# A change to a kernel

A Trainium2 kernel in Tile. Each change is traced through the code before it is run; then its result is given, and at the end why.

## The inputs

From the reference program:

~~~python
D_MODEL = 1024
BATCH = 1
SEQ = 1024
DEPTH = 2
CTX_LEN = 256
GRID_W = 64
D_MIX = D_MODEL
D_SSD = D_MIX // 2
SSD_HEAD_DIM = 64
SSD_HEADS = D_SSD // SSD_HEAD_DIM
SSD_GROUPS = 2
SSD_HPG = SSD_HEADS // SSD_GROUPS
SSD_STATE = 128
SSD_CONV = 3
SSD_CHUNK = 128
D_S5 = D_MIX - D_SSD
S5_CH = 16
S5_GROUPS = D_S5 // S5_CH
S5_STATE = 64
FFN_CONV = 3
D_FF = 2816
XBC_DIM = D_SSD + 2 * SSD_GROUPS * SSD_STATE
D_PROJ = D_SSD + XBC_DIM + 2 * SSD_HEADS + D_S5
NORM_EPS = 1e-6
kernel_name = 'hybrid_bidir_ssd_s5_flow_block'
~~~

The reference program's inputs, by name, type and shape:

~~~text
x: float32 [1, 1024, 1024]
c: float32 [1, 1024]
ctx: float32 [1, 256, 1024]
c_ctx: float32 [1024]
w_ada: float32 [2, 1024, 6144]
b_ada: float32 [2, 6144]
g_pre_mix: float32 [2, 1024]
g_post_mix: float32 [2, 1024]
g_pre_ffn: float32 [2, 1024]
g_post_ffn: float32 [2, 1024]
w_in: float32 [2, 1024, 2064]
ssd_conv_w: float32 [2, 3, 1024]
ssd_conv_b: float32 [2, 1024]
ssd_dt_bias: float32 [2, 2, 8]
ssd_a_log: float32 [2, 2, 8]
ssd_d: float32 [2, 8]
ssd_norm_g: float32 [2, 512]
s5_a_re: float32 [2, 2, 32, 64]
s5_a_im: float32 [2, 2, 32, 64]
s5_log_dt: float32 [2, 2, 32]
s5_b_re: float32 [2, 32, 64, 16]
s5_b_im: float32 [2, 32, 64, 16]
s5_c_re: float32 [2, 32, 16, 64]
s5_c_im: float32 [2, 32, 16, 64]
s5_d: float32 [2, 512]
s5_glu_w: float32 [2, 512, 512]
s5_glu_b: float32 [2, 512]
w_out: float32 [2, 1024, 1024]
ffn_w_up: float32 [2, 1024, 5632]
ffn_conv_w: float32 [2, 3, 5632]
ffn_conv_b: float32 [2, 5632]
ffn_w_down: float32 [2, 2816, 1024]
~~~

## The kernel

This version passes the check below. Parts that the changes do not touch are left out, as marked.

~~~python
import math
from contextlib import ExitStack
import concourse.bass as bass
import concourse.tile as tile
from concourse import mybir
from concourse._compat import with_exitstack
F32 = mybir.dt.float32
F32R = mybir.dt.float32r
I32 = mybir.dt.int32
AF = mybir.ActivationFunctionType
OP = mybir.AluOpType
AX = mybir.AxisListType
P = 128
D = 1024
KT = D // P
SEQ = 1024
CTX = 256
TOK = SEQ + CTX
DEPTH = 2
NCH = TOK // P
NG = 32
GP = 16
NS = 64
CH = 16
T8 = 8
GAP = 2
CA = TOK // 8 + GAP
EPS = 1e-6
MAGIC = 12582912.0
HB = 640
# ... lines 31 to 37 left out
        self.kern, self.eng, self.last = kern, eng, None
# ... lines 39 to 47 left out
class Kern:
# ... lines 49 to 51 left out
        self.pe, self.sp = Queue(self, tc.nc.tensor), Queue(self, tc.nc.sync)
        self.bg, self.fg, self.late, self.flags, self.fgn, self.ytb = [], [], [], set(), 1, 2
    def pools(self):
        tc, ctx = self.tc, self.ctx
        self.const = ctx.enter_context(tc.tile_pool(name="const", bufs=1))
        self.par = ctx.enter_context(tc.tile_pool(name="par", bufs=2))
# ... lines 58 to 62 left out
        self.dram = ctx.enter_context(tc.tile_pool(name="dram", bufs=1, space=bass.MemoryType.DRAM))
    def pool(self, name, bufs=1, **kw):
        return self.tc.tile_pool(name=name, bufs=bufs, reuse_waits="tile", **kw)
    def tick(self, n=1):
        for _ in range(n):
            late, self.late = self.late, []
            for k, f in late:
                if k:
                    self.late.append((k - 1, f))
                else:
                    f()
            for _ in range(self.fgn):
                while self.fg and next(self.fg[0], StopIteration) is StopIteration:
                    self.fg.pop(0)
            while self.bg:
                it = self.bg.pop(0)
                if next(it, StopIteration) is not StopIteration:
                    self.bg.append(it)
                    break
    def defer(self, k, f):
        self.late.append((k, f))
    def flush(self):
        while self.late:
            k, f = self.late.pop(0)
            f()
# ... lines 88 to 98 left out
        return self.pss.tile([P, 512], F32, name=name, tag="ps")
# ... lines 100 to 184 left out
    def s5_tables(self, l, pool, pa):
# ... lines 186 to 191 left out
        dcol = pool.tile([P, 4], F32, name="dcol")
# ... lines 193 to 273 left out
        T = dict(lam=lam, wt=self.dram.tile([P, GP, 2, 2, P], F32, name=f"wt{l}"),
                 ct=self.dram.tile([P, NG, 3 * P], F32, name=f"ct{l}"))
        self.T[l] = T
        return pw, cN, bb, dcol
    def s5_powers(self, par, j, n, rev, dg, G):
# ... lines 279 to 281 left out
        return a.rearrange("p k g -> p g k").unsqueeze(3).to_broadcast([P, G, n, CH])
    def s5_tabw(self, l, T, par, pool, engs):
        nc = self.nc
        pw, cN, bb, dcol = par
        G = 2
        def put(w, gs, d):
# ... lines 288 to 292 left out
            ws = pool.tile([P, G, 2 * P], F32, name="ws")
            nc.scalar.copy(ws.rearrange("p g n -> p (g n)"), ps)
            self.defer(1, lambda: self.sp.dma_start(T["wt"][:, gs, d].rearrange("p g j n -> p g (j n)"), ws))
        for e in range(GP // G):
            for d in range(2):
# ... lines 298 to 301 left out
                bq = lambda j: bb[:, j, d, gs].unsqueeze(2).to_broadcast([P, G, 8, CH])
                self.cmul(engs[d], w[0], w[1], self.s5_powers(par, 0, 8, d == 0, dg, G),
                          self.s5_powers(par, 1, 8, d == 0, dg, G), bq(0), bq(1), m[0], m[1])
                self.defer(0, lambda w=w, gs=gs, d=d: put(w, gs, d))
                yield
    def s5_tabc(self, l, T, par, pool, engs):
        nc, v = self.nc, self.nc.vector
        pw, cN, bb, dcol = par
        ct = T["ct"]
        kk = self.dram.tile([NG, CH, 15 * CH], F32, name=f"kk{l}")
        G = 2
# ... lines 313 to 330 left out
        def fold(pk, kks, q, d):
            pkv = pk[:, :P].rearrange("p (k c) -> p k c", c=CH)
            if d == 0:
                v.tensor_copy(kks[:, 7:15], pkv)
                v.scalar_tensor_tensor(kks[:, 7], self.eye16, dcol[:, q:q + 1], kks[:, 7], op0=OP.mult, op1=OP.add)
            else:
                v.tensor_copy(kks[:, 0:7], pkv[:, 0:7])
                v.tensor_tensor(kks[:, 7], pkv[:, 7], kks[:, 7], op=OP.add)
                self.defer(1, lambda: self.sp.dma_start(dap(kk, q * P * 240, [[240, P], [1, 240]]),
                                                        kks.rearrange("p k c -> p (k c)")))
        for q in range(4):
            kks = pool.tile([P, 15, CH], F32, name="kks")
            for d in range(2):
# ... lines 344 to 348 left out
                for e in range(2):
# ... lines 350 to 354 left out
                    cq = lambda j: cN[:, j, gs].unsqueeze(2).to_broadcast([P, G, 9, CH])
# ... lines 356 to 358 left out
                    self.defer(0, lambda cc=cc, pk=pk, d=d, g0=g0, e=e: put(cc, pk, d, g0, e))
                    if e == 1:
                        self.defer(0, lambda pk=pk, kks=kks, q=q, d=d: fold(pk, kks, q, d))
                    yield
        for _ in range(4):
            yield
        for s in range(T8):
            self.sp.dma_start(ct[s * CH:(s + 1) * CH, :, 2 * P:],
                              dap(kk, (7 - s) * CH, [[240, CH], [240 * CH, NG], [1, P]]))
    def s5_load(self, m, ud, ut, pool):
        U = pool.tile([P, 8, CA], F32, name="U8", bufs=2)
        for t in range(T8):
            self.sp.dma_start(U[t * CH:(t + 1) * CH],
                                   dap(ud, (m * P * T8 + t) * CA, [[T8 * CA, CH], [CH * T8 * CA, 8], [1, CA]]))
        self.defer(3, lambda: self.sp.dma_start(ut[:, 8 * m:8 * m + 8], U))
        return U
    def s5_inputs(self, T, m, U, X, pool):
        nc = self.nc
        for g in range(4 * m, 4 * m + 4):
            W = pool.tile([P, 2, 2, P], F32, name="tabW", bufs=2)
            self.sp.dma_start(W, T["wt"][:, g])
            for d in range(2):
                ps = self.psum()
                pv = ps[:, :2 * CA].rearrange("p (j c) -> p j c", j=2)
                for j in range(2):
                    for h in range(2):
                        self.pe.matmul(pv[h * NS:(h + 1) * NS, j], W[:, d, j, h * NS:(h + 1) * NS],
                                         U[:, 2 * (g % 4) + h], start=True, stop=True, tile_position=(0, h * NS))
                nc.scalar.copy(X[:, :, d * GP + g, 1 - d:1 - d + CA], pv)
        for d in range(2):
            self.s5_pairs(T, X, d, m, False)
    def s5_pairs(self, T, X, d, m, post, pool=None):
        v = self.nc.vector
        cs, n = CA + 1, CA // 2
# ... lines 393 to 397 left out
        lam = T["lam"][:, 0, :, d * GP + 4 * m:d * GP + 4 * m + 4].unsqueeze(3)
        lm = [lam[:, 0:1].to_broadcast([P, 2, 4, n]), lam[:, 1:3].to_broadcast([P, 2, 4, n])]
        t = pool.tile([P, 2, 4, n], F32, name="sp") if post else \
            self.wp.tile([P, 2, 4, n], F32, name="sp", tag="adaw", bufs=1)
# ... lines 402 to 404 left out
    def s5_scan(self, T, X, pool):
        v = self.nc.vector
        cs = CA + 1
# ... lines 408 to 410 left out
        lam = T["lam"][:, 1].rearrange("p r (d g) -> p r d g", d=2)
        lm = lam[:, 0:1].to_broadcast([P, 2, 2, GP]), lam[:, 1:3]
        nc_ = CTX // T8
        for s in range(CA // 2 - GAP // 2):
            if s == 0:
                continue
            if s < nc_ // 2:
                cf, cb = 2 * s + 2, nc_ - 2 - 2 * s
            else:
                cf = 2 * s + GAP + 2
                cb = CA - 2 - (2 * s - nc_)
            if s == nc_ // 2:
                v.tensor_copy(X[:, :, 0:GP, nc_ + GAP], X[:, :, 0:GP, nc_])
                v.tensor_copy(X[:, :, GP:, CA], X[:, :, GP:, 0])
            cur = col(cf, cb)
            t1 = pool.tile([P, 2, 2, GP], F32, name="sc1", bufs=2)
            t2 = pool.tile([P, 2, 2, GP], F32, name="sc2", bufs=2)
            v.tensor_tensor(t1, col(cf - 2, cb + 2), lm[0], op=OP.mult)
            v.tensor_tensor(t2, col(cf - 2, cb + 2, True), lm[1], op=OP.mult)
            v.tensor_tensor(cur, cur, t1, op=OP.add)
            v.tensor_tensor(cur, cur, t2, op=OP.add)
            yield
    def s5_save(self, X, xh, d):
        tail = self.sp.tail
        for h in range(2):
            for j in range(2):
                i = self.sp.dma_start(xh[:, h, j * NS:(j + 1) * NS, d].rearrange("g n c -> n g c"),
                                      X[h * NS:(h + 1) * NS, j, d * GP:(d + 1) * GP, d:d + CA])
                self.order(i, tail)
    def s5_out(self, T, ut, xh, yd, pool, c0=0):
        nc = self.nc
        n = CA - c0
# ... lines 443 to 456 stand in the diff
            if q < 0:
                yield
                continue
            C_, K_, U_, H_ = L.pop(q)
            if q % 4 == 0:
                Y = pool.tile([P, 8, CA], F32, name="Y8")
            r = 2 * (q % 2)
            ps = self.psum()
            pv = ps[:, :2 * CA].rearrange("p (j c) -> p j c", j=2)
            for h in range(2):
                self.pe.matmul(pv[:, h, c0:], K_[:, r + h], U_[:, r + h, c0:], start=True, stop=False)
                for d in range(2):
                    self.pe.matmul(pv[:, h, c0:], C_[:, h, d], H_[:, h, d, c0:], start=False, stop=d == 1)
            r = 2 * (q % 4)
            nc.scalar.copy(Y[:, r:r + 2, c0:], pv[:, :, c0:])
            if q % 4 == 3:
                for t in range(T8):
                    self.sp.dma_start(dap(yd, ((q // 4) * P * T8 + t) * CA + c0,
                                          [[T8 * CA, CH], [CH * T8 * CA, 8], [1, n]]),
                                      Y[t * CH:(t + 1) * CH, :, c0:])
            yield
    def params(self, l, q):
        nc, I, par = self.nc, self.I, self.par
        v = nc.vector
        pr = self.prs[l] = {}
# ... lines 482 to 485 left out
        off = {}
        for nm, n in segs:
            q.dma_start(rows[r:r + n], dap(I[nm], l * n * P, [[P, n], [1, P]]))
            off[nm] = r
            r += n
        yield
        ps = self.psum()
# ... lines 493 to 495 left out
        for nm, n in segs:
            pr[nm] = cols[:, off[nm]:off[nm] + n]
# ... lines 498 to 518 left out
        pr["dt_bias"], pr["dcol"] = small[:, 0:16], small[:, 32:36]
# ... lines 520 to 525 left out
    def cond(self):
# ... lines 527 to 530 left out
        ps = self.psum()
        self.pe.transpose(ps[:, :16], rows, self.ident[:16, :16])
        self.cv = self.const.tile([P, KT, 62], F32, name="cv")
        v.memset(self.cv, 0.0)
        nc.scalar.activation(self.cv[:, :, 30:32].rearrange("p k r -> p r k"),
                             ps[:, :16].rearrange("p (r k) -> p r k", r=2), AF.Silu)
    def ada(self, l, pr, blocks, tags, ahead, gap=0):
# ... lines 538 to 543 left out
        raws, ps = {}, None
        for n in range(len(todo) + ahead):
# ... lines 546 to 551 left out
            if n >= ahead:
                i, k2 = todo[n - ahead]
                raw = raws.pop(n - ahead)
                if ps is None:
# ... lines 556 to 561 left out
            for _ in range(1 + gap):
# ... lines 563 to 566 left out
        ps = self.psum()
# ... lines 568 to 571 left out
        v.tensor_tensor(pr["ada"][:, c0:c0 + 4 * nb].rearrange("p (i j) r -> p i j r", j=4),
                        ps[:, :4 * m].rearrange("p (j i r) -> p i j r", j=4, r=2),
                        pr["b_ada"][:, c0:c0 + 4 * nb].rearrange("p (i j) -> p i j", j=4).unsqueeze(3)
                        .to_broadcast([P, nb, 4, 2]), op=OP.add)
    def modvec(self, pr, which):
        v, par = self.nc.vector, self.par
        a = pr["ada"]
        def g(nm):
            return pr[nm].unsqueeze(2).to_broadcast([P, 8, 2])
# ... lines 581 to 589 left out
        pr[which] = t
    def split(self, src, nk, n=P, eng=None):
        nc = self.nc
        raw = self.wp.tile([P, KT * P], F32, name="raw")
        hi = self.wp.tile([P, KT * P], F32R, name="whi")
        lo = self.wp.tile([P, KT * P], F32R, name="wlo")
        m = nk * n
        self.sp.last = nc.sync.dma_start(raw[:, :m].rearrange("p (k n) -> p k n", n=n), src)
# ... lines 598 to 601 left out
    def mm3(self, ps, w, a, sl, first=True, last=True):
        mm = self.nc.tensor.matmul
        whi, wlo = w
        for k, (ahi, alo) in enumerate(a):
            mm(ps, whi[:, k], ahi[:, sl], start=first and k == 0, stop=False)
            mm(ps, whi[:, k], alo[:, sl], start=False, stop=False)
            i = mm(ps, wlo[:, k], ahi[:, sl], start=False, stop=last and k == len(a) - 1)
        self.pe.last = i
    def unit(self, n, dt=F32, name="un"):
        return self.act.tile([P, UN], dt, name=name, tag="act")[:, :n]
    def stats(self, xs, n, pool, bufs=3):
# ... lines 613 to 615 left out
        nc.scalar.activation(acc, xs[0], AF.Square)
        for x in xs[1:]:
# ... lines 618 to 622 left out
        ps = self.psum()
# ... lines 624 to 626 left out
        self.rstd(rs[:, :nt], ps[:, :nt], nt, len(xs) * P)
        R = acc
        yield
        for j0 in range(0, nt, 4):
            m = min(4, nt - j0)
            ps = self.psum()
            for j in range(m):
                self.pe.matmul(ps[:, j * P:(j + 1) * P], rs[:, j0 + j:j0 + j + 1].to_broadcast([P, P]), self.ident,
                                 start=True, stop=True)
            nc.scalar.copy(R[:, j0 * P:(j0 + m) * P], ps[:, :m * P])
        return R
    def segs(self, t0, n):
        c = max(0, min(CTX - t0, n))
        return [(slice(a, b), r) for a, b, r in ((0, c, 1), (c, n, 0)) if a < b]
    def prenorm(self, xs, blk, R, A, B, out, pool):
        nc, v = self.nc, self.nc.vector
        t0, n, _ = blk
        for k in range(KT):
            t = pool.tile([P, n], F32, name="pn_t", tag="nt")
            v.tensor_tensor(t, xs[k], R, op=OP.mult)
            for sl, r in self.segs(t0, n):
                nc.scalar.activation(t[:, sl], t[:, sl], AF.Identity, bias=B[:, k, r:r + 1], scale=A[:, k, r:r + 1])
            out.append(self.split_act(t, n))
            yield
    def split_act(self, t, n):
        hi, lo = self.unit(n, F32R, "ahi"), self.unit(n, F32R, "alo")
# ... lines 653 to 655 left out
    def postnorm(self, xs, blk, G, pool, save):
        nc, v = self.nc, self.nc.vector
        t0, n, _ = blk
        R = yield from self.stats(xs, n, pool)
        for k in range(KT):
            xk = pool.tile([P, n], F32, name="xk", tag="nt")
            self.sp.dma_start(xk, self.xd[:, k, t0:t0 + n])
            v.tensor_tensor(xs[k], xs[k], R, op=OP.mult)
            for sl, r in self.segs(t0, n):
                v.scalar_tensor_tensor(xs[k][:, sl], xs[k][:, sl], G[:, k, r:r + 1], xk[:, sl], op0=OP.mult, op1=OP.add)
            if save:
                self.sp.dma_start(self.xd[:, k, t0:t0 + n], xs[k])
            yield
    def load_block(self, blk, pool):
        nc = self.nc
        t0, n, _ = blk
        xt = pool.tile([P, KT, HB], F32, name="xt", tag="big", bufs=2)
        for j in range(n // P):
            t = self.wp.tile([P, D], F32, name="tok", tag="raw" if j % 2 else "whi")
            tok = t0 + j * P
            src = dap(self.I["ctx"], tok * D, [[D, P], [1, D]]) if tok < CTX else \
                dap(self.I["x"], (tok - CTX) * D, [[D, P], [1, D]])
            self.sp.dma_start(t, src)
            for h in range(2):
# ... lines 680 to 682 left out
                nc.scalar.copy(xt[:, 4 * h:4 * h + 4, j * P:(j + 1) * P], ps.rearrange("p (k t) -> p k t", k=4))
        return [xt[:, k] for k in range(KT)]
    def save_block(self, xs, blk):
        t0, n, _ = blk
        for k in range(KT):
            self.sp.dma_start(self.xd[:, k, t0:t0 + n], xs[k])
    def store_out(self, xs, blk, pool):
        nc = self.nc
        t0, n, _ = blk
        for j in range(n // P):
            for h in range(2):
                ps = self.psum()
                for k in range(4):
                    self.pe.transpose(ps[:, k * P:(k + 1) * P], xs[4 * h + k][:, j * P:(j + 1) * P], self.ident)
                ob = pool.tile([P, 512], F32, name="ob", tag="nt")
                nc.scalar.copy(ob, ps)
                self.sp.dma_start(dap(self.out, (t0 - CTX + j * P) * D + h * 512, [[D, P], [1, 512]]), ob)
            yield
    def win(self, l, c0, n=P):
        return dap(self.I["w_in"], l * D * 2064 + c0, [[2064, P], [P * 2064, KT], [1, n]])
    def proj(self, w, H, parts):
        for b, o, n in parts:
            ps = self.psm.tile([P, 512], F32, name="mm")[:, :n]
            self.mm3(ps, w, H[b], slice(o, o + n))
            yield b, BLK0[b][0] + o, n, ps
            self.tick()
    def proj_u(self, l, H, m, parts, ud, pool, eng):
        nc = self.nc
        w = self.split(self.win(l, 1552 + m * P), KT, eng=eng)
        for b, (c0, nc_) in enumerate(((0, HB // T8 + GAP), (HB // T8 + GAP, HB // T8))):
            ub = pool.tile([P, T8, 82], F32, name="ub", tag="cv", bufs=2)[:, :, :nc_]
            if b == 0:
                nc.gpsimd.memset(ub[:, :, CTX // T8:CTX // T8 + GAP], 0.0)
            for _, t0, n, ps in self.proj(w, H, [x for x in parts if x[0] == b]):
                c = t0 // T8 + (GAP if t0 >= CTX else 0) - c0
                nc.scalar.copy(ub[:, :, c:c + n // T8], ps.rearrange("p (c t) -> p t c", t=T8))
            self.defer(0, lambda b=ub, c0=c0, n=nc_: self.sp.dma_start(ud[m * P:(m + 1) * P, :, c0:c0 + n], b))
    def proj_dt(self, l, H, parts, dtT):
        nc, g = self.nc, self.nc.gpsimd
        raw = self.wp.tile([P, KT, 16], F32, name="rawdt", tag="raw")
        self.sp.dma_start(raw, self.win(l, 1536, 16))
        dhi = self.wp.tile([P, KT, P], F32R, name="dhi", tag="whi")
        dlo = self.wp.tile([P, KT, P], F32R, name="dlo", tag="wlo")
        g.memset(dhi.bitcast(F32), 0.0)
        g.memset(dlo.bitcast(F32), 0.0)
        for d in range(2):
            s = slice(32 * d, 32 * d + 8)
            nc.scalar.copy(dhi[:, :, s], raw[:, :, 8 * d:8 * d + 8])
            g.tensor_tensor(dlo[:, :, s], raw[:, :, 8 * d:8 * d + 8], dhi[:, :, s].bitcast(F32), op=OP.subtract)
# ... lines 732 to 743 stand in the diff
        m = -(-n // -(-n // 384))
        for a in range(0, n, m):
            c = min(m, n - a)
            t = pool.tile([P, 384], F32, name="cvt", bufs=2)[:, :c]
            b = o + a
            nc.scalar.activation(t, raw[:, b:b + c], AF.Identity, bias=pr["ssd_conv_b"][:, i:i + 1], scale=w[0])
            for k in (1, 2):
                x = raw[:, b + k:b + k + c]
                if pp:
                    p = pp.tile([P, 384], F32, name="cvp")[:, :c]
                    nc.scalar.activation(p, x, AF.Copy, scale=w[k])
                    g.tensor_tensor(t, t, p, op=OP.add)
                else:
                    v.scalar_tensor_tensor(t, x, w[k], t, op0=OP.mult, op1=OP.add)
            nc.scalar.activation(t, t, AF.Silu)
            self.defer(1, lambda t=t, a=a, c=c: self.sp.dma_start(xbc[4 + i, :, tok + a:tok + a + c], t))
    def proj_conv(self, l, H, i, parts, xbc, pr, halo, pool, pp):
        nc, g = self.nc, self.nc.gpsimd
        w = self.split(self.win(l, (4 + i) * P), KT, eng=nc.gpsimd)
        o = CTX + 2
        for b in range(2):
            part = [x for x in parts if x[0] == b]
            if not part:
                continue
# ... lines 768 to 776 left out
            for _, t0, n, ps in self.proj(w, H, part):
                p0 = t0 - HB + 2 if b else (1 if t0 < CTX else o + 1 + t0 - CTX)
                nc.scalar.copy(cv[:, p0:p0 + n], ps)
            if b:
                self.conv(cv, 0, HB + 1, i, HB - 1, xbc, pr, pool, pp)
            else:
                if ctx:
                    self.conv(cv, 0, CTX, i, 0, xbc, pr, pool, pp)
                n = HB - CTX
                self.conv(cv, o, n - 1, i, CTX, xbc, pr, pool, pp)
                g.tensor_copy(halo[:, i], cv[:, o + n - 1:o + n + 1])
    def ssd_pre(self, dtT, pr, cumr, keep, pool, S):
# ... lines 789 to 791 left out
        for j0, m in ((0, 3), (3, 2)):
# ... lines 793 to 795 left out
            for h in range(2):
                pvs.append((5 * h + j0, m, ps[:, :m * P].rearrange("p (c k) -> p c k", k=P)[:, :, 64 * h:64 * h + 40]))
# ... lines 798 to 800 left out
        for c0, m, pv in pvs:
            for d in range(2):
                v.tensor_tensor(v3(x)[:, c0:c0 + m, 8 * d:8 * d + 8], pv[:, :, 32 * d:32 * d + 8],
                                pr["dt_bias"][:, None, 8 * d:8 * d + 8].to_broadcast([P, m, 8]), op=OP.add)
# ... lines 805 to 817 left out
        v.scalar_tensor_tensor(v3(dA), v3(dt), -1.0, pr["ea"][:, None, :].to_broadcast([P, NCH, 16]),
                               op0=OP.mult, op1=OP.mult)
        yield
        ps = self.psum()
# ... lines 822 to 827 left out
        ps = self.psum()
# ... lines 829 to 839 left out
        ps = self.psum()
# ... lines 841 to 850 left out
    def ssd_xe(self, xs, c, d, S, pool):
        xe = pool.tile([P, 8, 64], F32, name="xe", tag="yt", bufs=self.ytb)
        self.nc.gpsimd.tensor_tensor(xe, xs.rearrange("p (h e) -> p h e", h=8),
                                     S["te"][:, c, d].unsqueeze(2).to_broadcast([P, 8, 64]), op=OP.mult)
        return xe
    def ssd_sum(self, bt, xe):
        ps = self.psum()
# ... lines 858 to 861 left out
    def ssd_state(self, cs, S, xbc, dr, pool):
        nc = self.nc
        XB, XT, XE = {}, {}, {}
        hb = None
        for t in range(len(cs) + 3):
            if t < len(cs):
                c = cs[t]
                XB[t] = pool.tile([P, 6, P], F32, name="xb", bufs=2)
                self.sp.dma_start(XB[t], xbc[4:10, :, c * P:(c + 1) * P].rearrange("m p t -> p m t"))
            t -= 1
            if 0 <= t < len(cs):
                c, xb = cs[t], XB.pop(t)
                xt = XT[t] = pool.tile([P, 768], F32, name="xs", bufs=3)
# ... lines 875 to 877 left out
                nc.scalar.copy(xt[:, :512], ps)
# ... lines 879 to 881 left out
                nc.scalar.copy(xt[:, 512:], ps[:, :2 * P])
                if c != 2:
                    XE[t] = self.ssd_xe(xt[:, :512], c, 1, S, pool)
            t -= 1
            if 0 <= t < len(cs):
                c, xt = cs[t], XT.pop(t)
                self.sp.dma_start(dr["xt"][c], xt)
                if c != 2:
                    hb = self.ssd_chain(self.ssd_sum(xt[:, 512:], XE.pop(t)), hb, c, 1, S, pool, "hb")
                    self.defer(1, lambda c=c, hb=hb: self.sp.dma_start(dr["hb"][c], hb))
            yield
    def ssd_chain(self, cur, prev, c, d, S, pool, tag):
# ... lines 894 to 896 left out
        et = S["etot"][:, c, d].unsqueeze(2).to_broadcast([P, 8, 64])
        if prev is None:
# ... lines 899 to 901 left out
            nc.scalar.copy(t, cur)
            g.tensor_tensor(v8(h), v8(prev), et, op=OP.mult)
            g.tensor_tensor(h, h, t, op=OP.add)
        else:
            g.tensor_tensor(v8(h), v8(prev), et, op=OP.mult)
            v.tensor_tensor(h, cur, h, op=OP.add)
        return h
    def ssd_loads(self, c, dr, xbc, out, pool):
        nc = self.nc
        C = dict(c=c)
        C["xt"] = pool.tile([P, 768], F32, name="xso", bufs=3)
        self.sp.dma_start(C["xt"], dr["xt"][c])
        if out:
            C["R"] = []
            for d in range(2):
                R = pool.tile([P, 8, P], F32, name="R", bufs=5)
                self.sp.dma_start(R, dap(dr["cum"], (c * 16 + d * 8) * P, [[0, P], [P, 8], [1, P]]))
                C["R"].append(R)
            C["bc"] = pool.tile([P, 4, P], F32, name="bc", bufs=3)
            self.last = self.sp.dma_start(C["bc"], xbc[8:12, :, c * P:(c + 1) * P].rearrange("m p t -> p m t"))
        return C
    def ssd_first(self, C, hf, S, xbc, dr, pool):
        nc, v = self.nc, self.nc.vector
        c, xt = C["c"], C["xt"]
        C["hf"] = hf
# ... lines 927 to 934 stand in the diff
                self.sp.dma_start(C["hb"], dr["hb"][0 if c == NCH - 1 else c + 1])
            cb = self.psum()
            for g in range(2):
                self.pe.matmul(cb[:, g * P:(g + 1) * P], C["bc"][:, g], C["bc"][:, 2 + g], start=True, stop=True)
            C["ec"] = []
            for d, hp in ((0, C["hf"]), (1, C["hb"])):
                R = C["R"][d]
                ec = pool.tile([P, 4, P], F32, name="ec", bufs=4)
                if hp is not None:
                    for h in range(2):
                        nc.scalar.activation(ec[h * 64:(h + 1) * 64], R[h * 64:(h + 1) * 64, h::2], AF.Exp)
                for h in range(8):
                    v.scalar_tensor_tensor(R[:, h], R[:, h], S["lcum"][:, c, d, h:h + 1], self.mask[:, d],
                                             op0=OP.subtract, op1=OP.min)
                nc.scalar.activation(R, R, AF.Exp)
                C["ec"].append(ec)
        if "R" in C:
            M, E = C["R"]
            v.tensor_tensor(M, M, E, op=OP.add)
            for g in range(2):
                v.tensor_tensor(M[:, 4 * g:4 * g + 4], M[:, 4 * g:4 * g + 4],
                                cb[:, None, g * P:(g + 1) * P].to_broadcast([P, 4, P]), op=OP.mult)
# ... lines 957 to 963 stand in the diff
            self.pe.matmul(yd[o:o + 64, (h // 2) * P:(h // 2 + 1) * P], xs[:, h * 64:(h + 1) * 64], M[:, h],
# ... lines 965 to 984 stand in the diff
            if a >= e:
                continue
            sl = slice(a - tok, e - tok)
            for k in range(4):
                v.scalar_tensor_tensor(Y[b][k][:, a - t0:e - t0], yp[:, k, sl], pr["ssd_norm_g"][:, k:k + 1], R[:, sl],
                                       op0=OP.mult, op1=OP.mult)
    def s5_gate(self, l, yd, t0, segs, pieces, Y, pr):
        nc, v = self.nc, self.nc.vector
        tot = sum(n for _, n in segs)
        G, GS = [], []
        for k in range(4):
            g = self.unit(tot, name="g5")
            for o, n in segs:
                c0 = (t0 + o) // T8 + (GAP if t0 + o >= CTX else 0)
                self.sp.dma_start(g[:, o:o + n].rearrange("p (t c) -> p t c", t=T8),
                                  yd[k * P:(k + 1) * P, :, c0:c0 + n // T8])
            G.append(g)
        yield
        for k in range(4):
            nc.scalar.activation(G[k], G[k], AF.Gelu_apprx_tanh)
            GS.append(self.split_act(G[k], tot))
        yield
        for m in range(4):
            w = self.split(dap(self.I["s5_glu_w"], l * 512 * 512 + m * P, [[512, P], [P * 512, 4], [1, P]]), 4, eng=nc.gpsimd)
            s = self.unit(tot, name="sg")
            for si, o, n in pieces:
                ps = self.psm.tile([P, 512], F32, name="mm")[:, :n]
                self.mm3(ps, w, GS, slice(o, o + n))
                nc.scalar.activation(s[:, o:o + n], ps, AF.Tanh, bias=pr["hglu_b"][:, m:m + 1], scale=0.5)
                v.scalar_tensor_tensor(s[:, o:o + n], s[:, o:o + n], 1.0, G[m][:, o:o + n], op0=OP.add, op1=OP.mult)
            for o, n in segs:
                nc.scalar.activation(Y[4 + m][:, o:o + n].rearrange("p (c t) -> p c t", t=T8),
                                     s[:, o:o + n].rearrange("p (t c) -> p c t", t=T8), AF.Copy, scale=0.5)
            yield
    def wout(self, l, blk, y, new, mt):
        nc = self.nc
        a = [self.split_act(y[k], blk[1]) for k in range(KT)]
        for m in range(KT):
            w = self.split(dap(self.I["w_out"], l * D * D + m * P, [[D, P], [P * D, KT], [1, P]]), KT)
            out = new()
            mt.append(out)
# ... lines 1026 to 1030 left out
    def ffn(self, l, blk, h2, new, pr, pool, ng):
        nc, v = self.nc, self.nc.vector
        t0, n, pieces = blk
# ... lines 1034 to 1038 left out
        for i in range(ng):
            e = j + (nt - j) // (ng - i)
            groups.append(list(range(j, e)))
            j = e
        def up_tile(j):
            half = []
            for s in range(2):
                ft = s * nt + j
                w = self.split(dap(self.I["ffn_w_up"], l * D * F + ft * P, [[F, P], [P * F, KT], [1, P]]), KT, eng=nc.gpsimd if s or l else None)
                c = pool.tile([P, n], F32, name="fc", bufs=self.fcb)
                for o, m in pieces:
                    row = CTX if t0 + o < CTX else 64
# ... lines 1051 to 1053 left out
                    nc.scalar.activation(cp, ps, AF.Identity, bias=f[3][:, ft:ft + 1], scale=f[1][:, ft:ft + 1])
# ... lines 1055 to 1060 left out
                half.append(c)
                self.tick()
            nc.scalar.activation(half[0], half[0], AF.Silu)
# ... lines 1064 to 1069 left out
        for gi, grp in enumerate(groups):
# ... lines 1071 to 1076 left out
            for m in range(KT):
                w = self.split(dap(self.I["ffn_w_down"], (l * self.dff + grp[0] * P) * D + m * P,
                                   [[D, P], [P * D, len(grp)], [1, P]]), len(grp), eng=nc.gpsimd)
                if gi == 0:
                    acc.append(new())
                self.tick()
# ... lines 1083 to 1090 left out
    def mods(self, l, cbs, which, par=False, gap=0):
        if par:
            yield from self.params(l, self.sp)
        yield from self.ada(l, self.prs[l], cbs, ("adaw",), 1, gap)
        for w in which:
            self.modvec(self.prs[l], w)
    def chain(self, l, blk, mt, out, pool):
        pr = self.prs[l]
        yield from self.postnorm(mt, blk, pr["G1"], pool, True)
        R = yield from self.stats(mt, blk[1], pool)
        yield from self.prenorm(mt, blk, R, pr["A2"], pr["ada"][:, 24:32], out, pool)
    def s5_setup(self, l, side, engw, engc):
        pt = self.stack.enter_context(self.pool(f"tp{l}", side=side))
        with self.pool(f"s5a{l}", side=side) as pa:
            tp = yield from self.s5_tables(l, pt, pa)
        yield from self.s5_wtab(l, tp, side, engw)
        yield from self.s5_ctab(l, tp, side, engc)
    def s5_wtab(self, l, tp, side, eng):
        with self.pool(f"s5w{l}", side=side) as pb:
            yield from self.s5_tabw(l, self.T[l], tp, pb, eng)
            for _ in range(4):
                yield
    def s5_ctab(self, l, tp, side, eng):
        with self.pool(f"s5c{l}", side=side) as pb:
            yield from self.s5_tabc(l, self.T[l], tp, pb, eng)
    def open_keep(self, l):
        es = ExitStack()
        return es, es.enter_context(self.pool(f"keep{l}", side="right"))
    def layer(self, l, H):
        nc, dr = self.nc, self.dram
        pr = self.prs[l]
        last = l == DEPTH - 1
        g = nc.gpsimd
        blks = BLK1 if last else BLK0
        ud = dr.tile([512, T8, CA], F32, name=f"ud{l}")
        yd = dr.tile([512, T8, CA], F32, name=f"yd{l}")
        xh = dr.tile([GP, 2, P, 2, CA], F32, name=f"xh{l}")
        ut = dr.tile([P, NG, CA], F32, name=f"ut{l}")
        xbc = dr.tile([12, P, TOK], F32, name=f"xbc{l}")
        ds = dict(xt=dr.tile([NCH, P, 768], F32, name=f"xt{l}"), hb=dr.tile([NCH, P, 512], F32, name=f"hb{l}"),
                  cum=dr.tile([NCH * 16, P], F32, name=f"cum{l}"))
        p0, p1 = [[(b, o, n) for o, n in BLK0[b][2]] for b in range(2)]
        pz = [(0, CTX, HB - CTX)] + p1 if last else p0 + p1
# ... lines 1134 to 1136 left out
        S = {}
        with self.pool(f"in{l}", side="right") as pool:
            conv = lambda i, p, pp=None: self.proj_conv(l, H, i, p, xbc, pr, halo, pool, pp)
            for i in range(4):
                conv(i, p0)
            if l:
                while self.fg:
                    self.tick()
                self.flush()
# ... lines 1146 to 1148 left out
            X = px.tile([P, 2, 32, CA + 1], F32, name="X")
            T = self.T[l]
            dtT = self.unit(HB, name="dtT")
            with self.pool(f"u{l}") as pu:
                load = lambda m: self.s5_load(m, ud, ut, pu)
                put = lambda m, U: self.s5_inputs(T, m, U, X, pu)
                u = lambda m: self.proj_u(l, H, m, p0 + p1, ud, pool, g)
                u(0)
                u(1)
                U = [load(0)]
                u(2)
                while "tabw" in self.flags:
                    self.tick()
                put(0, U[0])
                U.append(load(1))
                u(3)
                put(1, U[1])
                U.append(load(2))
                self.proj_dt(l, H, p0 + p1, dtT)
                put(2, U[2])
                U.append(load(3))
                conv(4, p0 + p1)
                put(3, U[3])
                self.flush()
            nc.gpsimd.memset(X[:, :, 0:GP, 0], 0.0)
            def recur():
                yield from self.s5_scan(T, X, px)
                for d in range(2):
                    for m in range(4):
                        self.s5_pairs(T, X, d, m, True, post)
                        yield
            scan = recur()
            def go(n):
                for _ in range(n):
                    next(scan, None)
            post = lefts.enter_context(self.pool(f"sp{l}"))
            with self.pool(f"cp{l}") as pp, self.pool(f"pre{l}") as p2:
                sg = self.ssd_pre(dtT, pr, ds["cum"], keep, p2, S)
                next(sg)
                for i, p in ((5, p0 + p1), (6, pz), (7, pz)):
                    go(10)
                    conv(i, p, pp)
                    next(sg, None)
            while "tabs" in self.flags:
                self.tick()
            self.flush()
        if l == 0:
            self.tabs.close()
        with self.pool(f"inb{l}", side="right") as pool:
            with self.pool(f"cq{l}", 2) as pp:
                for i in range(4):
                    go(10)
                    conv(i, p1, pp)
            go(200)
        wz = lambda m: self.split(self.win(l, m * P), KT, eng=g)
        with self.pool(f"za{l}", side="right") as pool, self.pool(f"st{l}") as p3:
            self.ytb = 3
# ... lines 1206 to 1215 stand in the diff
        lefts.close()
# ... lines 1217 to 1233 stand in the diff
        bg = work()
        def fill(it, n):
            for _ in range(n):
                next(it, None)
        pl = pool
        pool = rights.enter_context(self.pool(f"ssd{l}", side="right"))
        self.ytb = 3
        hf, norms = None, []
        for t in range(NCH + 2):
            if t + 1 < NCH and t + 1 not in C:
                C[t + 1] = self.ssd_loads(t + 1, ds, xbc, t + 1 >= first, pl)
            if t < NCH:
                hf = self.ssd_first(C[t], hf, S, xbc, ds, pool)
            for i in norms:
                next(i, None)
            c = t - 1
            if first <= c < NCH:
                if c % 2 == 0:
# ... lines 1252 to 1262 stand in the diff
        rights.close()
        pn = es.enter_context(self.pool(f"n{l}", 3))
        pm = es.enter_context(self.pool(f"m{l}", 8))
        new = lambda: pm.tile([P, blks[0][1]], F32, name="acc")
        mt1, H2 = [], [[], []]
        it, ch = self.wout(l, blks[1], Y[1], new, mt1), self.chain(l, blks[0], mt, H2[0], pn)
        for _ in range(7):
            fill(it, 1)
            fill(ch, 3)
        for i in (it, ch):
            fill(i, 100)
        self.before = es
        self.stack = fs = ExitStack()
        pg = fs.enter_context(self.pool(f"f{l}", 2))
        self.fgn = 2
        self.fg = [self.chain(l, blks[1], mt1, H2[1], pn)]
        if not last:
            self.bg += [self.flag("A1", self.mods(1, range(4), ("A1",), True)),
                        self.s5_setup(1, "right", (g, g), (g, g))]
        self.fcb = 4 if last else 3
        H = [[], []]
        def finish(b, acc):
            blk = blks[b]
            yield from self.postnorm(acc, blk, pr["G2"], pn, not last)
            if last:
                yield from self.store_out(acc, blk, pn)
            else:
                R = yield from self.stats(acc, blk[1], pn)
                yield from self.prenorm(acc, blk, R, self.prs[1]["A1"], self.prs[1]["ada"], H[b], pn)
        for b, blk in enumerate(blks):
            acc = self.ffn(l, blk, H2[b], new, pr, pg, 3 if last else 5)
            if not last:
                while "A1" in self.flags:
                    self.tick()
                if b == 0:
                    self.bg.append(self.mods(1, range(4, 12), ("G1", "A2", "G2")))
            self.fg.append(finish(b, acc))
        while self.bg or last and self.fg:
            self.tick()
        self.flush()
        fs.close()
        return H
    def run(self):
# ... lines 1306 to 1308 left out
        self.xd = self.dram.tile([P, KT, TOK], F32, name="xd")
        self.prs = [None] * 2
        self.T = [None] * 2
        H = [[], []]
# ... lines 1313 to 1315 left out
        pt = self.tabs.enter_context(self.pool("tp0", side="right"))
        def run(it):
            try:
                while True:
                    next(it)
            except StopIteration as e:
                return e.value
        with self.pool("r0", side="right") as pool, self.pool("nr0", 3, side="right") as p2, self.pool("s5a0") as pa:
            par = self.params(0, g)
            next(par)
            xt = self.load_block(BLK0[0], pool)
            self.cond()
            it = self.ada(0, self.prs[0], range(4), ("raw", "wlo", "adaw", "raw", "wlo"), 5)
            for _ in range(8):
                next(it)
            next(par)
            st = self.stats(xt, HB, p2)
            next(st)
            for _ in range(3):
                next(it)
            next(st)
            for _ in range(3):
                next(it)
            R = run(st)
# ... lines 1340 to 1342 left out
            run(self.prenorm(xt, BLK0[0], R, *a, H[0], p2))
            tb = self.s5_tables(0, pt, pa)
            next(tb)
            xt1 = self.load_block(BLK0[1], pool)
            st = self.stats(xt1, HB, p2)
            next(st)
            run(par)
            next(tb)
            R = run(st)
            tp = run(tb)
            run(self.prenorm(xt1, BLK0[1], R, *a, H[1], p2))
            self.save_block(xt, BLK0[0])
            self.save_block(xt1, BLK0[1])
        tabc = self.flag("tabs", self.s5_ctab(0, tp, "right", (g, v)))
        def tabw():
            yield from self.s5_wtab(0, tp, "right", (g, v))
            self.fg.append(tabc)
        self.fg = [self.flag("tabw", tabw())]
        self.bg = [self.mods(0, range(4, 12), ("G1", "A2", "G2"), False, 1)]
        for l in range(DEPTH):
            H = self.layer(l, H)
# ... lines 1364 to 1372 left out
def kernel(**inputs):
# ... lines 1374 to 1376 left out
    from concourse import mybir as _mybir
    from concourse.bass_utils import run_bass_kernel_spmd as _run
# ... lines 1379 to 1385 left out
    for i, (shape, dtype) in enumerate(_OUTS):
        dt = _mybir.dt.from_np(_np.dtype(dtype))
        outs.append(nc.dram_tensor(f"out_{i}_dram", shape, dt, kind="ExternalOutput").ap())
# ... lines 1389 to 1392 left out
~~~

## The check

Each version is built for the chip and then run in the instruction-level simulator with its race detector on. The run must end, and the outputs must be finite and agree with the reference within bounds. A version can fail by a data race, a semaphore race, a deadlock, NaN or inf, wrong values, a read of memory that it has not written, or a refusal by the build. The simulator fills memory that was never written with NaN and refuses most reads of bytes that still belong to an earlier tile. Tile gives a tile its slot at its first write; tiles of one tag take their slots in the order in which the code first writes them, while other ready work may be reordered; a deadlock over slots is found when the kernel is built.

## Change 1, to the kernel above

~~~diff
--- before.py
+++ after.py
@@ -443,14 +443,14 @@
         L = {}
         for q in range(GP + 2):
             if q < GP:
-                C = pool.tile([P, 2, 2, P], F32, name="tabC", bufs=3)
+                C = self.unit(4 * P, name="tabC").rearrange("p (g d m) -> p g d m", g=2, d=2)
                 self.sp.dma_start(C.rearrange("p g d m -> p g (d m)"), T["ct"][:, 2 * q:2 * q + 2, :2 * P])
                 if q % 2 == 0:
-                    K = pool.tile([P, 4, P], F32, name="tabK", bufs=3)
+                    K = self.unit(4 * P, name="tabK").rearrange("p (g m) -> p g m", g=4)
                     self.sp.dma_start(K, T["ct"][:, 2 * q:2 * q + 4, 2 * P:])
-                    U = pool.tile([P, 4, CA], F32, name="U4", bufs=3)
+                    U = self.unit(4 * CA, name="U4").rearrange("p (g c) -> p g c", c=CA)
                     self.sp.dma_start(U, ut[:, 2 * q:2 * q + 4])
-                H = pool.tile([P, 2, 2, CA], F32, name="H", bufs=3)
+                H = self.unit(4 * CA, name="H").rearrange("p (h d c) -> p h d c", h=2, d=2)
                 self.sp.dma_start(H, xh[q].rearrange("h n d c -> n h d c"))
                 L[q] = C, K, U, H
             q -= 2
@@ -732,12 +732,19 @@
         for _, t0, n, ps in self.proj((dhi, dlo), H, parts):
             h = t0 // HB
             nc.scalar.copy(dtT[64 * h:64 * h + 64, t0 - h * HB:t0 - h * HB + n], ps[:64])
-    def proj_z(self, l, H, m, w, parts, xbc, pool, bufs=2, q=None):
+    def proj_z(self, l, H, m, w, parts, xbc, pool, tanh=False):
         nc = self.nc
         for _, t0, n, ps in self.proj(w, H, parts):
-            zb = pool.tile([P, 384], F32, name="zb", tag="cvt", bufs=bufs)[:, :n]
-            nc.scalar.activation(zb, ps, AF.Silu)
-            self.defer(0, lambda t0=t0, n=n, zb=zb: (q or self.sp).dma_start(xbc[m, :, t0:t0 + n], zb))
+            zb = pool.tile([P, 384], F32, name="zb", tag="cvt", bufs=2)[:, :n]
+            if tanh:
+                zt = pool.tile([P, 384], F32, name="zt")[:, :n]
+                nc.scalar.activation(zt, ps, AF.Tanh, scale=0.5)
+                nc.scalar.activation(zb, ps, AF.Copy, scale=0.5)
+                nc.vector.scalar_tensor_tensor(zb, zt, 1.0, zb, op0=OP.add, op1=OP.mult)
+            else:
+                nc.scalar.activation(zb, ps, AF.Silu)
+            self.defer(0, lambda t0=t0, n=n, zb=zb: self.sp.dma_start(xbc[m, :, t0:t0 + n], zb))
+            yield
     def conv(self, raw, o, n, i, tok, xbc, pr, pool, pp):
         nc, v, g = self.nc, self.nc.vector, self.nc.gpsimd
         w = [pr["ssd_conv_w"][:, 8 * k + i:8 * k + i + 1] for k in range(3)]
@@ -927,8 +934,8 @@
         if c < NCH - 1:
             hf = self.ssd_chain(self.ssd_sum(xt[:, 512:], self.ssd_xe(xt[:, :512], c, 0, S, pool)), hf, c, 0, S, pool, "hf")
         if "R" in C:
-            C["zx"] = pool.tile([P, 8, P], F32, name="zx", bufs=2)
-            self.sp.dma_start(C["zx"], xbc[0:8, :, c * P:(c + 1) * P].rearrange("m p t -> p m t"))
+            C["xf"] = pool.tile([P, 4, P], F32, name="xf", bufs=2)
+            self.sp.dma_start(C["xf"], xbc[4:8, :, c * P:(c + 1) * P].rearrange("m p t -> p m t"))
             C["hb"] = None
             if c != 1:
                 C["hb"] = pool.tile([P, 512], F32, name="hbl", bufs=2)
@@ -957,7 +964,7 @@
         return hf
     def ssd_second(self, C, pr, yp, pool):
         nc, v = self.nc, self.nc.vector
-        M, xs, zx, bc = C["R"][0], C["xt"], C["zx"], C["bc"]
+        M, xs, bc = C["R"][0], C["xt"], C["bc"]
         yd = self.psum()
         for h in range(8):
             o = (h % 2) * 64
@@ -965,20 +972,22 @@
                              start=True, stop=True, tile_position=(0, o))
         v4 = lambda a: a.rearrange("p (k t) -> p k t", k=4)
         Y = pool.tile([P, 4, P], F32, name="Y", tag="yt", bufs=self.ytb)
-        nc.gpsimd.tensor_tensor(Y, zx[:, 4:8], pr["dcol"].unsqueeze(2).to_broadcast([P, 4, P]), op=OP.mult)
+        nc.gpsimd.tensor_tensor(Y, C["xf"], pr["dcol"].unsqueeze(2).to_broadcast([P, 4, P]), op=OP.mult)
         v.tensor_tensor(Y, v4(yd), Y, op=OP.add)
-        for hp, ec in zip((C["hf"], C["hb"]), C["ec"]):
-            if hp is None:
-                continue
+        off = [(hp, ec) for hp, ec in zip((C["hf"], C["hb"]), C["ec"]) if hp is not None]
+        for hp, ec in off:
             yo = self.psum()
             for k in range(4):
                 self.pe.matmul(yo[:, k * P:(k + 1) * P], hp[:, k * P:(k + 1) * P], bc[:, 2 + k // 2],
                                  start=True, stop=True)
             v.tensor_tensor(ec, v4(yo), ec, op=OP.mult)
-            v.tensor_tensor(Y, Y, ec, op=OP.add)
-        nc.gpsimd.tensor_tensor(yp, Y, zx[:, 0:4], op=OP.mult)
-    def ssd_norm(self, yp, tok, Y, blks, pr, pool):
+            v.tensor_tensor(yp if hp is off[-1][0] else Y, Y, ec, op=OP.add)
+    def ssd_norm(self, yp, tok, xbc, Y, blks, pr, pool):
         v = self.nc.vector
+        z = pool.tile([P, 4, 2 * P], F32, name="z", bufs=1)
+        self.sp.dma_start(z, xbc[0:4, :, tok:tok + 2 * P].rearrange("m p t -> p m t"))
+        yield
+        self.nc.gpsimd.tensor_tensor(yp, yp, z, op=OP.mult)
         R = yield from self.stats([yp[:, k] for k in range(4)], 2 * P, pool, 2)
         for b, (t0, n, _) in enumerate(blks):
             a, e = max(tok, t0), min(tok + 2 * P, t0 + n)
@@ -1206,10 +1215,12 @@
             ws = [wz(0), wz(1)]
             st = self.ssd_state([1, 0] + list(range(NCH - 1, 1, -1)), S, xbc, ds, p3)
             self.fg, self.fgn = [st], 2
-            self.proj_z(l, H, 0, ws[0], pz, xbc, pool)
+            for _ in self.proj_z(l, H, 0, ws[0], pz, xbc, pool):
+                pass
             for d in range(2):
                 self.s5_save(X, xh, d)
-            self.proj_z(l, H, 1, ws[1], pz, xbc, pool)
+            for _ in self.proj_z(l, H, 1, ws[1], pz, xbc, pool):
+                pass
             while self.fg:
                 self.tick()
             self.flush()
@@ -1217,17 +1228,17 @@
         pool = rights.enter_context(self.pool(f"ssda{l}", side="right"))
         first = 0 if not last else 2
         C = {c: self.ssd_loads(c, ds, xbc, c >= first, pool) for c in range(first + 2)}
-        with self.pool(f"zb{l}", side="right") as p2, self.pool(f"so{l}") as p3:
-            self.fg = [self.s5_out(T, ut, xh, yd, p3, CTX // T8 + GAP if last else 0)]
-            for m in (2, 3):
-                self.proj_z(l, H, m, wz(m), pz, xbc, p2, 3, g)
-            while self.fg:
-                self.tick()
-            self.flush()
         self.fgn = 1
-        Y = [[self.unit(n, name="Y") for _ in range(KT)] for _, n, _ in blks]
-        mt = []
+        Y, mt = [], []
         def work():
+            with self.pool(f"zb{l}") as p2:
+                for m in (2, 3):
+                    yield from self.proj_z(l, H, m, wz(m), pz, xbc, p2, True)
+                self.flush()
+            for _, n, _ in blks:
+                Y.append([self.unit(n, name="Y") for _ in range(KT)])
+            with self.pool(f"so{l}") as p2:
+                yield from self.s5_out(T, ut, xh, yd, p2, CTX // T8 + GAP if last else 0)
             for b, (t0, n, ps) in enumerate(blks):
                 sg = ps if b == 0 else [(0, n)]
                 yield from self.s5_gate(l, yd, t0, sg, [(0, o, c) for o, c in ps], Y[b], pr)
@@ -1252,11 +1263,12 @@
                     yp = pool.tile([P, 4, 2 * P], F32, name="yp", bufs=2)
                 self.ssd_second(C[c], pr, yp[:, :, (c % 2) * P:(c % 2 + 1) * P], pool)
                 if c % 2:
-                    norms.append(self.ssd_norm(yp, (c - 1) * P, Y, blks, pr, pool))
+                    norms.append(self.ssd_norm(yp, (c - 1) * P, xbc, Y, blks, pr, pool))
+                    next(norms[-1])
             if t == 9:
                 fill(bg, 100)
                 bg = self.wout(l, blks[0], Y[0], lambda: self.unit(blks[0][1], name="mt"), mt)
-            fill(bg, (2, 4, 4, 4, 4, 4, 4, 3, 3, 3, 3, 2)[t])
+            fill(bg, (4, 5, 5, 5, 4, 4, 4, 4, 4, 3, 3, 2)[t])
         for i in norms:
             fill(i, 5)
         fill(bg, 100)
~~~

### Trace

1. The diff, in order.
 - `s5_out`: `tabC`, `tabK`, `U4` and `H` move from a local pool to `self.unit` (pool `self.act`, tag "act").
 - `proj_z`: becomes a generator. With `tanh=True` it adds tile `zt` and a tanh form of SiLU. Its store goes on `self.sp`.
 - `ssd_first`: `zx` (8 rows) becomes `xf` (rows 4 to 7 of `xbc`).
 - `ssd_second`: uses `xf`, and the last `tensor_tensor` writes `yp`.
 - `ssd_norm`: loads `z` (bufs=1), yields, then multiplies `yp` by it.
 - `layer`: the first two `proj_z` calls are drained by loops. `work()` now holds `proj_z` 2 and 3, the creation of `Y`, and `s5_out`. Norms get an early `next`, and the fill counts change.

2. Drained calls. `for _ in self.proj_z(l, H, 0, ...): pass` runs the whole generator. `self.defer(0, ...)` comes before `yield`, and on resumption `proj` runs `self.tick()`, which issues the store. The sequence is the former one. Closed.

3. Are rows 2 and 3 of `xbc` stored before `z` is loaded? Layer 0: `pz = p0 + p1`. The CTX split and the 384-column `zb` give at least two parts in block 0, and 640 columns give two in block 1. With four parts, two calls make 8 yields. Fills are 4 at t=0 and 5 at t=1, so 9 steps are done before t=2. The ninth leaves the loop, runs `self.flush()`, appends `Y` and enters `s5_out`. The first norm is made at t=2 (c=1), and `next(norms[-1])` loads tokens 0 to 255 after that. Last layer: three parts, 6 yields, first norm at t=4. Rows 0 and 1 were flushed earlier. The write precedes the read in code order, and the dependency is on a tracked DRAM tile.

4. Is `Y` filled when a norm indexes it? Norms get the list object, and `Y[b][k]` is used only after `stats`, from t=3 on. Both lists were appended at step 9, and `s5_gate(..., Y[b], ...)` comes later in the same generator. Closed.

5. Does the extra yield delay a norm past `wout` at t=9? Pair (4,5) is created at t=6. Before, its first `next` was at t=7. Now the extra `next` at t=6 consumes the extra yield, so `stats` starts at t=7 as before. `run` calls `next(st)` twice and then finishes it, so `stats` has at least two yields; with two, the norm ends at t=9 in `for i in norms`, which stands ahead of the `wout` creation. The timing is exactly the old one, whatever the hidden yield count.

6. Slots of `yp` and `z`. `yp` has bufs=2: pair 0 allocates at t=1, pair 1 at t=3, pair 2 at t=5, and the norm schedule is unchanged. `z` has bufs=1: loaded at t=2 and last read by the gpsimd multiply at t=3; the next load is issued at t=4. `acc` in `stats` keeps its schedule. No cycle.

7. `ssd_second`. c=0: `hf` is None and `hb` exists, so `off` has one entry. c=1: `hb` is None and `hf` exists. Middle chunks have two entries, and c=9 has both. `off[-1][0]` is the same object as the last `hp`, so `yp` is written exactly once per chunk with Y plus the last `ec` term. Every column of the [P, 4, 256] tile is written by the two calls before the gpsimd multiply. Vector writes SBUF from SBUF, which is legal. (Y)·z equals the former product.

8. Tanh form. `zt = tanh(0.5x)` and `zb = 0.5x`; `(zt + 1) * zb` is x·sigmoid(x), that is SiLU. Both ScalarE reads of `ps` come before the yield, so no `mm` bank is carried over. `zt` has one slot, released by the vector operation. The vector operation reads and writes `zb` at identical elements. ScalarE's `Copy` is in every table set by the Trainium skill's page "ScalarE: Activation LUTs".

9. Pools. `zb` opens inside `work` on the left side after `lefts.close()`, and closes before `so` opens. `ssd` opens on the right. During the chunk loop no printed line opens another left pool; `pn` and `pm` come after `fill(bg, 100)`. Stack order holds.

10. Does `work` finish soon enough? Layer 0 has 8 + 18 + 6 + 6 = 38 yields on the printed lines; the fills through t=8 sum to 39, and t=9 adds `fill(bg, 100)`. Finished before `wout` in any case.

11. Act ring. `H` holds 32 units (two blocks, eight k, hi and lo), last read by `proj_z(3)`. `s5_out` allocates only after that. Its look-ahead holds about three C, three H, two K and two U, ten units, beside at most 16 `Y`. That is below the 32 already freed. The gate adds 4 + 8 + `sg` after C, K, U, H have been consumed. DMA writes waiting for a slot wait on PE reads that stand earlier in the code, so no circular wait appears.

12. Does `4 * CA` fit a unit? CA = 160 + 2 = 162, hence 648 elements, while the largest other unit is HB = 640. `UN` stands in a left-out line. Were it 640, the 648 columns would not fit and the build would fail. No printed line decides this; it remains an open risk of a refusal.

13. Space. `zx` took 2 × 4096 = 8192 B; `xf` takes 2 × 2048 and `z` 4096, again 8192 B. New beside the `ssd` pool: `zb` 3072 + `zt` 1536 = 4608 B, then `Y8` 8·162·4 = 5184 B. The growth is about 5 KiB at a point whose total cannot be formed.

14. Ticks. `self.bg` of layer 0 must deliver `G1` before `chain` starts. The old block ticked 8 times plus one or two for the rest of `s5_out`; now there are 8. The body of `ada` and the loop of `wout` are left out, so nothing printed shows a shortage.

15. `s5_out` data. `xh` and `ut` are written by `s5_save` and by the deferred `s5_load`, both flushed earlier. C, K, U, H are fully written by their DMAs for the ranges read. `L.pop(q)` keeps references two steps, and C_ is read before later tiles can need its slot.

16. Weighing. The ordering and slot suspicions close on printed lines. The riskiest new access is the `z` load of rows 2 and 3, closed by `self.flush()` at step 9, ahead of t=2. What remains is the width `UN` against 648 and about 5 KiB of SBUF, either of which would show as a build refusal. The forecast is a pass, with refusal as the main alternative.

Verdict before the run: it passes the check (chance of passing: 70 in 100).

### Result

The version passed the check.

## Why change 1 passed

A near version produced NaN or inf:

~~~text
NonfiniteError: xbc0_835 has 32768 nan elements, 25%
~~~

From that version to this one (the hunks that bear on the fault; 2 others are left out):

~~~diff
--- before.py
+++ after.py
@@ -935,6 +935,6 @@
             hf = self.ssd_chain(self.ssd_sum(xt[:, 512:], self.ssd_xe(xt[:, :512], c, 0, S, pool)), hf, c, 0, S, pool, "hf")
         if "R" in C:
-            C["zx"] = pool.tile([P, 8, P], F32, name="zx", bufs=2)
-            self.sp.dma_start(C["zx"], xbc[0:8, :, c * P:(c + 1) * P].rearrange("m p t -> p m t"))
+            C["xf"] = pool.tile([P, 4, P], F32, name="xf", bufs=2)
+            self.sp.dma_start(C["xf"], xbc[4:8, :, c * P:(c + 1) * P].rearrange("m p t -> p m t"))
             C["hb"] = None
             if c != 1:
@@ -983,8 +982,11 @@
                                  start=True, stop=True)
             v.tensor_tensor(ec, v4(yo), ec, op=OP.mult)
-            v.tensor_tensor(Y, Y, ec, op=OP.add)
-        nc.gpsimd.tensor_tensor(yp, Y, zx[:, 0:4], op=OP.mult)
-    def ssd_norm(self, yp, tok, Y, blks, pr, pool):
+            v.tensor_tensor(yp if hp is off[-1][0] else Y, Y, ec, op=OP.add)
+    def ssd_norm(self, yp, tok, xbc, Y, blks, pr, pool):
         v = self.nc.vector
+        z = pool.tile([P, 4, 2 * P], F32, name="z", bufs=1)
+        self.sp.dma_start(z, xbc[0:4, :, tok:tok + 2 * P].rearrange("m p t -> p m t"))
+        yield
+        self.nc.gpsimd.tensor_tensor(yp, yp, z, op=OP.mult)
         R = yield from self.stats([yp[:, k] for k in range(4)], 2 * P, pool, 2)
         for b, (t0, n, _) in enumerate(blks):
@@ -1262,9 +1264,10 @@
                 self.ssd_second(C[c], pr, yp[:, :, (c % 2) * P:(c % 2 + 1) * P], pool)
                 if c % 2:
-                    norms.append(self.ssd_norm(yp, (c - 1) * P, Y, blks, pr, pool))
+                    norms.append(self.ssd_norm(yp, (c - 1) * P, xbc, Y, blks, pr, pool))
+                    next(norms[-1])
             if t == 9:
                 fill(bg, 100)
                 bg = self.wout(l, blks[0], Y[0], lambda: self.unit(blks[0][1], name="mt"), mt)
-            fill(bg, (4, 4, 5, 5, 4, 4, 4, 4, 4, 3, 3, 2)[t])
+            fill(bg, (4, 5, 5, 5, 4, 4, 4, 4, 4, 3, 3, 2)[t])
         for i in norms:
             fill(i, 5)
~~~

The most fragile point is that `proj_z` for m = 2 and 3 now runs inside `work()`, driven by `fill(bg, ...)` at the end of each trip. Rows 2 and 3 of `xbc` must therefore be stored in code order before anything loads them.

The near version still loaded `xbc[0:8, ...]` into `zx` inside `ssd_first`. At t = 0 that load precedes every `fill`, so neither row has been written for chunk 0. `zx` holds 8 · 128 · 128 = 131072 elements, and the two rows hold 32768, exactly the 25% in the message. Chunk 0 of layer 0 is thus the likely site. In the kernel before the change, the same load was protected by the block that ran both `proj_z` calls and `self.flush()` before the loop.

The passing version loads only `xbc[4:8, ...]` there. It fetches the gate rows in `ssd_norm`, first reached by `next(norms[-1])` at t = 2 for tokens 0 to 255. By then 4 + 5 = 9 steps have run, covering 8 `proj_z` yields and the flush. In the last layer the first norm comes at t = 4, after 19 steps against 6 yields.

The deciding rule comes from the code and the message: a dependency only orders a read after a write that the code has already issued. A load issued earlier reads unwritten bytes.

On a chip. No chip run of this version is shown, and a pass in the simulator leaves that open.

The trace in hindsight. The forecast was right. Step 3 decided it: it asked who stores rows 2 and 3 before `z` reads them, and counted yields against fills in both layers. Steps 5 and 6 closed the shifted norm schedule and the single `z` slot. The result settles the doubt of step 12 about `UN` against 648, the space doubt of step 13 and the tick doubt of step 14 for this build. Steps 12 and 14 rested on left-out lines, and step 5 took the yield count of `stats` from its use in `run`. For tokens 0 to 255 the row 3 store is already issued on the sixth step, so the near version's 8 steps by t = 2 would also cover this load.

To carry over. When a producer moves from before a loop into a generator advanced inside it, find every load of its output and count the generator steps issued before the first such load, in each layer. A load covering several rows must be split or issued later, or the producer run further before it, if only some of them are ready.
